# A change to a kernel

A Trainium2 kernel in raw Bass. Each change is traced through the code before it is run; then its result is given, and at the end why.

## The inputs

From the reference program:

~~~python
D_MODEL = 1024
BATCH = 1
SEQ = 256
DEPTH = 2
N_MIXERS = 2
SSM_EXPAND = 2
SSM_D_INNER = SSM_EXPAND * D_MODEL
SSM_HEADDIM = 64
SSM_N_HEADS = SSM_D_INNER // SSM_HEADDIM
SSM_N_GROUPS = 8
SSM_HEADS_PER_GROUP = SSM_N_HEADS // SSM_N_GROUPS
SSM_D_STATE = 128
SSM_CONV_K = 4
SSM_CHUNK = 128
SSM_CONV_DIM = SSM_D_INNER + 2 * SSM_N_GROUPS * SSM_D_STATE
SSM_IN_DIM = SSM_D_INNER + SSM_CONV_DIM + SSM_N_HEADS
ATTN_HEAD_DIM = 64
ATTN_N_HEADS = D_MODEL // (2 * ATTN_HEAD_DIM)
ATTN_V_DIM = 2 * ATTN_HEAD_DIM
ATTN_QKV_DIM = 3 * D_MODEL
ROT_DIM = ATTN_HEAD_DIM // 4
ROPE_THETA = 500000.0
Q_BLOCK = 128
MOE_GROUPS = 4
MOE_EXPERTS_PER_GROUP = 8
MOE_N_EXPERTS = MOE_GROUPS * MOE_EXPERTS_PER_GROUP
MOE_TOP_K = 2
MOE_D_FF = 512
MOE_BLOCK = 128
DEEPNORM_ALPHA = (2 * DEPTH) ** 0.25
DEEPNORM_BETA = (8 * DEPTH) ** -0.25
NORM_EPS = 1e-5
N_SSM_LAYERS = (DEPTH + N_MIXERS - 1) // N_MIXERS
N_ATTN_LAYERS = DEPTH // N_MIXERS
N_META = 16
EXPAND = 2
BLOCK = 128
def setup_inputs(seed=0):
    out = dict(first_inputs(seed))
    for name, value in second_inputs(seed + 1).items():
        if name != "x":
            out[name + "_2"] = value
    return out
def setup_inputs(seed=0):
    import zlib
    import numpy as np
    out = dict(_drawn_inputs(seed))
    spreads = {}
    factors = {'ssm_d': 5.437,
     'ssm_norm_w': 3.256,
     'attn_lam_k2': 3.53,
     'attn_subln_w': 5.825,
     'norm_g_2': 6.636,
     'mla_g_q_lat_2': 8.0,
     'mla_g_kv_lat_2': 8.0,
     'mla_g_qn_2': 8.0,
     'mla_g_kn_2': 8.0,
     'swa_g_qn_2': 8.0,
     'swa_g_kn_2': 8.0,
     'swa_sink_2': 8.0,
     'lru_b_a_2': 64.0,
     'lru_b_x_2': 63.924,
     'lru_conv_b_2': 8.0}
    for name, (base, spread) in spreads.items():
        noise = np.random.default_rng([zlib.crc32(name.encode()), seed]).standard_normal(out[name].shape)
        drawn = base * np.exp(spread * noise) if base else spread * noise
        out[name] = jnp.asarray(drawn.astype(out[name].dtype))
    for name, factor in factors.items():
        out[name] = (out[name] * factor).astype(out[name].dtype)
    return out
~~~

## The kernel

This version passes the check below. Parts that the changes do not touch are left out, as marked.

~~~python
import itertools
import math
from contextlib import ExitStack
import numpy as np
import concourse.bass as bass
from concourse import mybir
ALU = mybir.AluOpType
ACT = mybir.ActivationFunctionType
AXX = mybir.AxisListType.X
F32 = mybir.dt.float32
BF16 = mybir.dt.bfloat16
I32 = mybir.dt.int32
U32 = mybir.dt.uint32
U16 = mybir.dt.uint16
NSLOT = 7
# ... lines 16 to 38 left out
class Sig:
    def __init__(self, sem, keys, after=None):
        self.sem, self.keys, self.raised, self.after = sem, list(keys), 0, after
        at = after.end if after else 0
        self.value = {k: at + i + 1 for i, k in enumerate(self.keys)}
        self.end = at + len(self.keys)
    def __call__(self, *key):
        return self.sem, self.value[key]
    def up(self, *key):
        assert self.keys[self.raised] == key, (self.keys[self.raised], key)
        assert not self.after or self.after.raised == len(self.after.keys)
        self.raised += 1
        return self.sem, 1
class Steps:
    def __init__(self, sem):
        self.sem, self.n = sem, 0
    def __call__(self):
        return self.sem, self.n
    def up(self):
        self.n += 1
        return self.sem, 1
class Banks:
    def __init__(self, banks):
        self.banks, self.i, self.gone, self.at = list(banks), 0, {}, {}
    def take(self, key, gone):
        b = self.banks[self.i % len(self.banks)]
        self.i += 1
        before, self.gone[id(b)], self.at[key] = self.gone.get(id(b)), gone, b
        return b, before
    def hold(self, key):
# ... lines 69 to 74 stand in the diff
    def __getitem__(self, key):
        return self.at[key]
def each(*ranges):
    return list(itertools.product(*ranges))
def bc(ap, axis, n):
    a = ap.unsqueeze(axis)
    s = list(a.shape)
    s[axis] = n
    return a.broadcast_to(s)
def area(t, at, shape):
    n = int(np.prod(shape))
    ap = t[:, at:at + n]
    if len(shape) == 2:
        ap = ap.rearrange("p (a b) -> p a b", a=shape[0])
    elif len(shape) == 3:
        ap = ap.rearrange("p (a b c) -> p a b c", a=shape[0], b=shape[1])
    elif len(shape) == 4:
        ap = ap.rearrange("p (a b c d) -> p a b c d", a=shape[0], b=shape[1], c=shape[2])
    return ap
class Arena:
    def __init__(self, t, size, at=0):
        self.t, self.size, self.at = t, size, at
    def __call__(self, *shape):
        n = int(np.prod(shape))
        assert self.at + n <= self.size, (self.at, n, self.size)
        a = area(self.t, self.at, shape)
        self.at += n
        return a
def build(nc, A, out):
    ctx = ExitStack()
    with ctx:
# ... lines 106 to 109 left out
        def sig(name, *ranges):
            return Sig(sem(name), each(*ranges))
        def then(before, *ranges):
            return Sig(before.sem, each(*ranges), before)
        ps = [ctx.enter_context(nc.psum_tensor(f"ps{i}", [128, 512], F32)) for i in range(8)]
        ring_t = sb("ring", [128, NSLOT, 4096])
# ... lines 116 to 145 left out
        def kview(k, n, n0=0, w=None):
            return lambda v: v[:, 0:k * n].rearrange("p (k n) -> p k n", k=k)[:, :, n0:n0 + (w or n)]
        def src(w, r0, r1, c0, c1):
            return w[r0:r1, c0:c1].rearrange("(k p) n -> p k n", p=128)
        def project(e, bout, lhs, rhs, ks, start=True, stop=True):
            ks = list(ks)
            for k in ks:
                i = e.matmul(bout, lhs(k), rhs(k), start=start and k == ks[0], stop=stop and k == ks[-1])
            return i
        G8, U8, H8 = range(8), range(8), range(8)
        ident_in = sem("ident_in")
        consts, late, ln_in, small_in, stored = sem("consts"), sem("late"), sem("ln_in"), sem("small_in"), sem("stored")
# ... lines 158 to 161 left out
        turned = Sig(sem("turned"), [(s, t, n) for s in ("x0", "m0", "f0", "m1") for t in range(2) for n in range(2)])
        xT_in = Sig(sem("xT_in"), [k for k in turned.keys if k[0] != "x0" or k[2] == 0])
        ln_var, ln_rs = Sig(sem("ln_var"), NORMS), Sig(sem("ln_rs"), NORMS)
        ln_out = Sig(sem("ln_out"), [k + (i,) for k in NORMS for i in range(2)])
# ... lines 166 to 173 left out
        tr_x, mm_cb, xd_in, Bl_in = sig("tr_x", G8), sig("mm_cb", G8), sig("xd_in", G8), sig("Bl_in", G8)
# ... lines 175 to 179 left out
        mm_y, mm_off, yv_in, off_in = sig("mm_y", G8), sig("mm_off", G8), sig("yv_in", G8), sig("off_in", G8)
# ... lines 181 to 193 left out
        last_mm = Sig(sem("last_mm"), [(l, n, t) for l, t, n in each(L2, range(2), range(2))])
# ... lines 195 to 201 left out
        qkv_mm, qkv_in = Sig(sem("qkv_mm"), QKV), Sig(sem("qkv_in"), QKV)
        roped = sig("roped", range(2), range(2))
        TQK = [(0, 0), (0, 1), (1, 0), (1, 1)]
        qkT_mm = Sig(sem("qkT_mm"), [k + (i,) for k in TQK for i in range(2)])
        qkT_in = Sig(sem("qkT_in"), qkT_mm.keys)
# ... lines 207 to 211 left out
        spl_abs, spl_ln = then(dt_abs, range(1)), then(dt_ln, range(1))
        ZR = [(0, 2), (0, 0), (0, 1), (1, 2), (1, 0), (1, 1)]
        z_sq, z_var, z_rs = Sig(y_sq.sem, ZR, y_sq), Sig(y_var.sem, ZR, y_var), Sig(sem("z_rs"), ZR)
        mz_in, mzT_in = then(ygT_in, range(1)), then(cs_in, range(1))
        mx_in = then(mzT_in, range(1))
        z_in = Sig(y_norm.sem, ZR[1:], y_norm)
        z_mm = Sig(tr_y.sem, [k + (n,) for k in ZR for n in range(2 if k[0] or k[1] < 2 else 1)], tr_y)
        zT_in = Sig(gated.sem, [k + (n,) for k in ZR[1:] for n in range(2)], gated)
        lat_mm = Sig(out_mm.sem, each((2, 0, 1), range(2)), out_mm)
        lat_in, lat_m = then(mz_in, range(2), range(2)), then(off_in, (1, 0))
        kp_in, hm_zero = then(dtA_in, range(1)), then(sl_rs, range(1))
        cleared = then(hm_zero, range(1))
        l_sq, l_var, l_rs, l_in = (sig(n, (2, 0, 1)) for n in ("l_sq", "l_var", "l_rs", "l_in"))
        LT = [(0, 0), (0, 1), (0, 2), (1, 0), (1, 1)]
        lT_mm, lT_in = Sig(sem("lT_mm"), LT), Sig(sem("lT_in"), LT)
        eg_mm, eg_in = then(mm_S, range(16)), then(expa_e, range(16))
        PQ = [(u, t) for u in U8 for t in range(2 if 0 < u < 4 else 3)]
        pq_mm, pk_mm = Sig(mm_y.sem, PQ, mm_y), Sig(mm_off.sem, [k for k in PQ if k[0] < 5], mm_off)
        pq_in = Sig(sem("pq_in"), [(u, t) for u in U8 for t in range(2 if u else 3)])
        pk_in = Sig(sem("pk_in"), [k for k in pq_in.keys if k[0] < 5])
        pq_m, pk_m, kp_u = then(dte_d, range(4, 8)), then(e_sub, (4,)), sig("kp_u", range(4))
        NR = [(0, 0), (1, 0)] + [x for u in range(1, 8) for x in ([(0, u), (1, u)] if u <= 4 else [(0, u)])]
        nr_sq, nr_var, nr_rs, nr_in = (Sig(sem(n), NR) for n in ("nr_sq", "nr_var", "nr_rs", "nr_in"))
        TU = [(i, u, j) for i, u in NR for j in range(3 if u < 4 else 2)]
        tu_mm, tu_in = Sig(sem("tu_mm"), TU), Sig(sem("tu_in"), TU)
        es_mm = Sig(mm_seg.sem, [(u, j, t) for u in U8 for j in range(2) for t in range(2 if j else 3)], mm_seg)
        es_exp = then(nega_e, U8, range(2), range(3))
        es_max, sk_exp, ep_in = sig("es_max", U8, range(2)), sig("sk_exp", range(4, 8), range(2)), sig("ep_in", U8, range(2))
        tp_mm = sig("tp_mm", U8, range(2), range(3))
        tp_a = Sig(sem("tp_a"), [(u, j, k) for u in U8 for j in range(2) for k in ((0, 1, 2) if u < 4 else (0, 2))])
        tp_v = Sig(sem("tp_v"), [(u, j, 1) for u in range(4, 8) for j in range(2)])
        ev_mm, ev_in, mv_in = sig("ev_mm", U8, range(2)), sig("ev_in", U8, range(2)), then(acT_in, range(1, 4))
        EO = [(0, 0, t, i) for t in range(2) for i in range(2)] + [(0, 8, 0, 0), (0, 8, 1, 0), (0, 0, 2, 0)] + [
            (0, 8, 0, 1), (0, 8, 1, 1), (0, 8, 2, 0)] + [
            (1, k, t, 0) for k in (0, 8) for t in ((2, 0, 1) if k else range(3))]
# ... lines 247 to 255 stand in the diff
            def __init__(self):
                self.sems = [sem(f"slot{i}") for i in range(NSLOT)] + [rows_in[0]]
                self.arrived, self.gone, self.chunks = [0] * NSLOT + [16 * 3], [None] * (NSLOT + 1), {}
                self.order = list(range(NSLOT + 1))
            def add(self, key, pieces, gone, slots=NSLOT):
                s = next(x for x in self.order if x < slots)
                self.last(s)
                self.arrived[s] += 16 * pieces
                self.chunks[key] = (s, self.arrived[s], self.gone[s])
                self.gone[s] = gone
            def last(self, s):
                self.order.remove(s)
                self.order.append(s)
            def view(self, *key):
                s = self.chunks[key][0]
                return xl[:, :] if s == NSLOT else ring_t[:, s, :]
            def __call__(self, *key):
                s, n, _ = self.chunks[key]
                return self.sems[s], n
            def before(self, *key):
                return self.chunks[key][2]
        ring = Ring()
        AHEAD = [[("qkv", 0, 0), ("qkv", 0, 1), ("qkv", 0, 2), ("qkv", 1, 2)],
                 [("lat", 0), ("lat", 1), ("eg", 0), ("uq", 0)]]
        for g in range(8):
            ring.add(("w", g), 1, mm_z(g))
            if g % 2 == 0:
                ring.add(("BC", g // 2), 1, mm_conv(g + 1, 1))
        for k0 in (0, 8):
            for n in range(2):
                ring.add(("wo", k0, n), 1, out_mm(k0, 1, n))
# ... lines 287 to 298 left out
        ring.gone[NSLOT - 1] = sc_mm(7, 1)
        for x in (NSLOT - 1, ring.chunks["ao", 0][0], ring.chunks["ao", 1][0]):
            ring.last(x)
        ring_moe(1)
        E = NSLOT - 2
        ring.add(("lat", 0), 1, lat_mm(1, 0), E)
        ring.add(("lat", 1), 1, lat_mm(1, 1), E)
        ring.add(("eg", 0), 1, eg_mm(3), E)
        ring.add(("uq", 0), 1, pq_mm(1, 1), E)
        ring.add(("ukv",), 1, pk_mm(3, 1), E)
        ring.add(("uq", 1), 1, pq_mm(3, 1), E)
        ring.add(("eg", 1), 1, eg_mm(7), E)
        ring.add(("eg", 2), 1, eg_mm(11), E)
        ring.add(("sq", 0), 1, pq_mm(5, 2), E)
        ring.add(("skv",), 1, pk_mm(4, 2), E)
        ring.add(("eg", 3), 1, eg_mm(15), E)
        ring.add(("sq", 1), 1, pq_mm(7, 2), E)
        ring.add(("eo", 0, 0), 1, eo_mm(0, 0, 2, 0), E)
        for n, k0 in ((0, 8), (1, 0), (1, 8)):
            ring.add(("eo", n, k0), 1, eo_mm(n, k0, 1 if n and k0 else 2, 0), E)
        for cb in range(8):
            if cb == 0 or cb == 4:
                if cb == 0:
                    ring.add(("ow", 0), 1, og_mm(0, 1), E)
                ring.add(("lru", cb // 4), 1, lr_mm(cb + 3, 7), E)
            if cb < 7:
# ... lines 325 to 331 stand in the diff
        t1, t2 = m(2, 32), m(2, 32)
        ssq, rsg = m(4), m(4)
        m = Arena(work, 7680)
        wdt = m(8, 32)
        zs, cv, cs = m(2, 2, 256), m(4, 256), m(2, 4, 256)
        xdt, xD, yv = m(2, 256), m(2, 256), m(2, 256)
        dec = m(2, 4, 128)
        segr, acT = lnb, zs[0:32, 0, 0, :]
        xde, Bl, S0 = m(256), m(128), m(256)
        m = Arena(small, 704)
        st, mv, rs_ = m(2, 2, 6), m(2, 2), m(2)
        m(2)
        gl, el, mk, wg, rk, oh, tmp = m(2, 8), m(2, 32), m(2, 32), m(2, 32), m(2, 32), m(2, 32), m(2, 32)
        gm, mx, mi, fi, s4 = m(2, 4), m(2, 8), m(2, 8), m(2, 8), m(2, 8)
        mxg, fe = m(2, 8), m(2, 8)
        wres, wtmp = m(2, 32), m(2, 32)
        m = Arena(work, 7680)
        S, SW, SWT = m(2, 2, 128), m(2, 2, 128), m(2, 2, 128)
        Sb = m(512).bitcast(BF16).rearrange("p (i t n) -> p i t n", i=2, t=2)
        xgT, sg, hs, hT = m(2, 8, 256), m(512), m(512), m(4, 128)
        rest = xgT[:, 1].rearrange("p k n -> p (k n)").rearrange("p (t n) -> p t n", t=2)
        ys, hb = area(big, 0, (1024,)), big[:, 1024:4096].bitcast(BF16).rearrange("p (i t n) -> p i t n", i=3, t=2)
        mst = small[:, 696:700]
        gx, hx, hTx = area(big, 2048, (512,)), area(big, 2560, (512,)), area(big, 3072, (4, 128))
        m = Arena(small, 704)
        cosT, sinT, ang, a2 = m(2, 8), m(2, 8), m(2, 8), m(2, 8)
        pf, lp, lam = m(2), m(2), m(4)
        mxs, sums, ss = [m(2, 2), m(2, 2)], [m(2, 2), m(2, 2)], m(4, 2)
        u4 = [m(2, 64) for _ in range(4)]
# ... lines 361 to 388 left out
        yT = area(big, 0, (16, 272))
# ... lines 390 to 397 left out
        ii, aa, tt = ([m(2, 2, 272), m(2, 2, 272)] for _ in range(3))
# ... lines 399 to 405 left out
        ab, eb, ob = Banks(ps), Banks(ps), Banks(ps)
# ... lines 407 to 414 left out
        def tensor_in(e, g, part):
            i = g % 2
            wv = kview(8, 512)(ring.view("w", g))
            wb = kview(8, 512)(ring.view("BC", g // 2))
            half, j = part // 2, part % 2
            if half < 2:
# ... lines 421 to 426 left out
                lw = wv[:, :, 256 + 128 * j:384 + 128 * j] if half == 0 else \
                    wb[:, :, 256 * j + 128 * i:256 * j + 128 * i + 128]
                last = project(e, ps[2 + half][:, j * 256:(j + 1) * 256], lambda k: lw[:, k, :],
# ... lines 430 to 432 left out
            else:
                if j == 0:
                    e.wait_ge(*(zs_in(g - 1) if g else ring("w", 0)))
                last = project(e, ps[7][:, j * 256:(j + 1) * 256], lambda k: xT[:, k, j * 128:(j + 1) * 128],
                               lambda k: wv[:, k, 0:256], range(8))
                if j == 1:
                    last.then_inc(*mm_z.up(g))
        def tensor_scan(e, g, part):
            i = g % 2
            BT, CT = cs[:, i, 2, :], cs[:, i, 3, :]
            if part == 0:
                e.wait_ge(*cs_in(g))
                if g:
                    e.wait_ge(*yv_in(g - 1))
# ... lines 447 to 456 left out
                last.then_inc(*mm_cb.up(g))
            elif part == 1:
                if g == 0:
                    for t in range(2):
                        b = ps[4 + t]
                        e.matmul(b[:, :], identb, negU.rearrange("p a b -> p (a b)"), start=True, stop=True)
                        for hh in range(4):
                            last = e.matmul(b[:, hh * 128:(hh + 1) * 128],
                                            dtA[:, t, hh:hh + 1].broadcast_to([128, 128]),
                                            triu, start=False, stop=True, skip_group_check=True)
# ... lines 467 to 472 left out
            elif part == 2:
                e.wait_ge(*dec_in(g))
                for t in range(2):
                    for hh in range(4):
                        last = e.matmul(ps[0][:, t * 256 + hh * 64:t * 256 + hh * 64 + 64], dec[:, t, hh, :],
                                        xdt[:, t, hh * 64:(hh + 1) * 64], start=True, stop=True)
# ... lines 479 to 490 left out
        def tensor_out(e, k0, t, n):
            if t == 0:
                e.wait_ge(*ring("wo", k0, n))
            if k0 == 0 and n == 0:
                e.wait_ge(*ygT_in(6))
            if k0 == 0 and t == 1:
                e.wait_ge(*(zs_in(7) if n == 0 else dec_d(7, 1)))
            if k0 == 8 and t == 0 and n == 0:
                e.wait_ge(*ygT_in(7))
            wv = kview(8, 512)(ring.view("wo", k0, n))
            project(e, oacc[t][n][:, :], lambda k: ygT[:, k, t * 128:(t + 1) * 128], lambda k: wv[:, k - k0, :],
                    range(k0, k0 + 8), start=k0 == 0, stop=k0 == 8).then_inc(*out_mm.up(k0, t, n))
        def tensor_router(e, l, bank, turn, idle):
# ... lines 504 to 506 left out
            for t in range(2):
# ... lines 508 to 520 left out
                for n in range(2):
                    e.wait_ge(*xT_in(s, t, n))
                    last = project(e, bank[t][:, 0:36], lambda k: xT[:, k, t * 128:(t + 1) * 128],
# ... lines 524 to 566 left out
        def tensor_hidden(e, l, p):
# ... lines 568 to 572 left out
            for name, b, done in (("mg", gate_b, gate_mm), ("mu", up_b, up_mm)):
# ... lines 574 to 577 left out
                for a in range(2):
# ... lines 579 to 581 left out
                    w = kview(8, 512)(ring.view(name, l, p, a))
# ... lines 583 to 594 left out
        def tensor_down(e, l, p):
            e.wait_ge(*hT_in(l, p))
            for n in range(2):
                e.wait_ge(*ring("md", l, p, n))
                w = kview(8, 512)(ring.view("md", l, p, n))
# ... lines 600 to 662 left out
        def tensor_crowded(e, l, i, x):
            xp, xd = Sig(x_pe, X_PE), Sig(x_dve, X_DVE)
            wgv, wuv, wdv = (kview(8, 512)(ring_t[:, n, :]) for n in spare[l])
            e.wait_ge(x_dma, 64)
            for t in range(2):
                for b, wv in ((ps[0], wgv), (ps[1], wuv)):
                    last = project(e, b[:, :], lambda k: xT[:, k, t * 128:(t + 1) * 128], lambda k: wv[:, k, :], range(8))
# ... lines 670 to 675 left out
                for n in range(2):
                    project(e, macc[t][n][:, :], lambda f: hTx[:, f, :], lambda f: wdv[:, 4 * n + f, :],
                            range(4), start=False, stop=False).then_inc(*xp.up(t, f"d{n}"))
        def scalar_crowded(e, l, i, x):
            xp, xd, xa = Sig(x_pe, X_PE), Sig(x_dve, X_DVE), Sig(x_act, X_ACT)
# ... lines 681 to 685 left out
        def vector_crowded(e, l, i, x):
            xp, xd, xa = Sig(x_pe, X_PE), Sig(x_dve, X_DVE), Sig(x_act, X_ACT)
# ... lines 688 to 704 left out
        def tensor_qkv(e, hg, w, t, ks=range(8)):
# ... lines 706 to 711 left out
            wv = kview(8, 512)(ring.view("qkv", hg, w))
            last = project(e, ab["qkv", hg, w, t][:, :], lambda k: xT[:, k, t * 128:(t + 1) * 128],
                           lambda k: wv[:, k, :], ks, start=ks[0] == 0, stop=ks[-1] == 7)
# ... lines 715 to 728 left out
        def tensor_scores(e, hd):
            hg, hh = hd // 4, hd % 4
# ... lines 731 to 741 left out
            for q0, k1 in ((0, 128), (128, 256)):
                for c, b in enumerate(bb):
                    pr = slice(64 * c, 64 * c + 64)
                    last = e.matmul(b[:, q0:q0 + k1], qT[hg][pr, hh, q0:q0 + 128], kT[hg][pr, hh, 0:k1], start=False,
                                    stop=True, skip_group_check=True)
# ... lines 747 to 756 left out
        def tensor_values(e, hd):
            hg, hh = hd // 4, hd % 4
# ... lines 759 to 765 left out
            v = vs_[hg][:, :, hh * 128:(hh + 1) * 128]
# ... lines 767 to 782 left out
        def tensor_attn_out(e, half, t, n):
            if half == 0:
                b, gone = ab.hold(("acc", t, n))
# ... lines 786 to 790 left out
            wv = kview(4, 1024)(ring.view("ao", half))[:, :, n * 512:(n + 1) * 512]
            for hp in range(2):
                e.wait_ge(*oT_in(half, hp))
                k = 4 * half + 2 * hp
                last = project(e, b[:, :], lambda k: oT[:, k, t * 128:(t + 1) * 128], lambda k: wv[:, k % 4, :],
# ... lines 796 to 873 left out
        def tensor_gate(e, n):
# ... lines 875 to 879 left out
            j, wv = n % 4, kview(8, 512)(ring.view("eg", n // 4))
            project(e, b[:, 0:272], lambda k: wv[:, k, j * 128:(j + 1) * 128], lambda k: xT[:, k, 0:272],
# ... lines 882 to 895 left out
        def tensor_rows(e, name, u, wv, cols, evict, evict_m, done):
            for t in range(3):
# ... lines 898 to 900 left out
                if t < 2:
                    last = project(e, b[:, 0:cols], lambda k: xT[:, k, t * 128:(t + 1) * 128], wv, range(8))
                else:
                    last = meta_proj(e, b, lambda k: mzT[:, k, :], wv, range(8), cols)
                last.then_inc(*done.up(u, t))
        def tensor_proj_q(e, u):
            if u < 4:
# ... lines 908 to 911 left out
                wq = kview(3, 768)(ring.view("uq", u // 2))
                for t in range(2):
# ... lines 914 to 916 left out
                    project(e, b[:, 0:384], lambda k: cqT[:, k, t * 128:(t + 1) * 128],
                            lambda k: wq[:, k, (u % 2) * 384:(u % 2) * 384 + 384], range(3)).then_inc(*pq_mm.up(u, t))
                if u == 0:
# ... lines 920 to 924 left out
                    wm = [kview(3, 768)(ring.view("uq", i)) for i in range(2)]
# ... lines 926 to 929 left out
            else:
                if u % 2 == 0:
                    e.wait_ge(*ring("sq", u // 2 - 2))
                wv = kview(8, 512)(ring.view("sq", u // 2 - 2))
                o = (u % 2) * 256
                tensor_rows(e, "pq", u, lambda k: wv[:, k, o:o + 256], 256, pq_in, pq_m, pq_mm)
        def tensor_proj_kv(e, u):
            if u < 4:
# ... lines 938 to 940 left out
                wkv = kview(2, 2048)(ring.view("ukv"))
                for t in range(2):
# ... lines 943 to 945 left out
                    project(e, b[:, :], lambda k: ckT[:, k, t * 128:(t + 1) * 128],
# ... lines 947 to 955 left out
            elif u == 4:
                e.wait_ge(*ring("skv"))
                wv = kview(8, 512)(ring.view("skv"))
                tensor_rows(e, "pk", u, lambda k: wv[:, k, :], 512, pk_in, pk_m, pk_mm)
# ... lines 960 to 1050 left out
        def tensor_even_out(e, n, k0, t, part=None):
            if k0 == 0 and not part:
                b, gone = eb.hold(("eo", n, t))
# ... lines 1054 to 1056 left out
            if t == (2 if n and k0 else 0) and not part:
                e.wait_ge(*ring("eo", n, k0))
                e.wait_ge(*(ev_in(3, 1) if k0 == 0 else ev_in(6, 1)))
            if (n, k0, t, part) in ((0, 8, 0, 1), (1, 8, 2, None)):
                e.wait_ge(*ev_in(7, 1))
            wv = kview(8, 512)(ring.view("eo", n, k0))
            cut = 6 if k0 else 4
            ks = range(8) if part is None else range(cut, 8) if part else range(cut)
            nt = 16 if t == 2 else 128
            first, final = k0 == 0 and ks[0] == 0, k0 == 8 and ks[-1] == 7
            if t == 2:
                last = meta_proj(e, b, lambda k: yT[:, k0 + k, 256:272], lambda k: wv[:, k, :], ks, 512, first, final)
            else:
                last = project(e, b[:, :], lambda k: yT[:, k0 + k, t * 128:t * 128 + nt], lambda k: wv[:, k, :], ks,
                               first, final)
            last.then_inc(*eo_mm.up(n, k0, t, part or 0))
            if k0 == 8 and n == 0 and part != 0:
                eb.give(b, eo_in(n, t))
        def tensor_even(e):
            e.wait_ge(*mzT_in(0))
            for t in (2, 0, 1):
# ... lines 1078 to 1080 left out
                for c, (a0, cols) in enumerate(((0, 512), (512, 192))):
# ... lines 1082 to 1088 left out
                    wv = kview(8, cols)(ring.view("lat", c))
                    if t < 2:
                        for n in range(2):
                            e.wait_ge(*zT_in(0, t, n))
                            last = project(e, b[:, 0:cols], lambda k: xT[:, k, t * 128:(t + 1) * 128],
                                           lambda k: wv[:, k, :], range(4 * n, 4 * n + 4), n == 0, n == 1)
                    else:
                        last = meta_proj(e, b, lambda k: mzT[:, k, :], lambda k: wv[:, k, :], range(8), cols)
# ... lines 1097 to 1161 left out
        def tensor_odd_first(e, name, c0, c1):
            e.wait_ge(*ring("ow", 0))
            wv = kview(8, 512)(ring.view("ow", 0))
            done, gone_in, skip = (oc_mm, oc_in, 0) if name == "oc" else (og_mm, og_in, 16)
            d0 = max(c0, skip)
            for j in range(2):
                if c0 == 0:
# ... lines 1169 to 1172 left out
                last = project(e, eb[name, 0, j][:, d0 - skip:c1 - skip], lambda k: wv[:, k, o:o + 128],
# ... lines 1174 to 1176 left out
        def tensor_odd_conv(e, cb):
            e.wait_ge(*ring("ow", cb))
            wv = kview(8, 512)(ring.view("ow", cb))
            for j in range(2):
                b, gone = eb.take(("oc", cb, j), oc_in(cb, j))
                if gone:
                    e.wait_ge(*gone)
                project(e, b[:, 0:272], lambda k: wv[:, k, j * 128:(j + 1) * 128], lambda k: xT[:, k, 0:272],
                        range(8)).then_inc(*oc_mm.up(cb, j))
        def tensor_odd_gate(e, cb):
            wv = kview(8, 512)(ring.view("ow", cb))
            for j in range(2):
                b, gone = eb.take(("og", cb, j), og_in(cb, j))
                if gone:
                    e.wait_ge(*gone)
                project(e, b[:, 0:256], lambda k: wv[:, k, 256 + j * 128:256 + (j + 1) * 128],
                        lambda k: xT[:, k, 16:272], range(8)).then_inc(*og_mm.up(cb, j))
        def tensor_odd_gates(e, cb):
            if cb % 4 == 0:
                e.wait_ge(*ring("lru", cb // 4))
            wl = ring.view("lru", cb // 4).rearrange("p (a r n e) -> p a r n e", a=2, r=2, n=8)
            e.wait_ge(*oc_in(cb, 1))
            for i, (ki, j, r) in enumerate(each(range(2), range(2), range(2))):
                b, gone = eb.take(("lr", cb, i), lr_in(cb, i))
                if gone:
                    e.wait_ge(*gone)
# ... lines 1203 to 1208 stand in the diff
            tensor_rms(e, 1, 1)
            tensor_odd_first(e, "og", 0, 144)
            eb.give(eb["eo", 1, 1], eo_in(1, 1))
            e.wait_ge(*zT_in(1, 1, 1))
# ... lines 1213 to 1239 stand in the diff
                e.matmul(ps[6][:, 0:128], ones[:, :], ones[:, :], start=True, stop=True)
            e.wait_ge(ident_in, 16)
            for t in range(2):
                e.wait_ge(x_in[t], 16)
                for n in range(2):
                    tensor_turn(e, "x0", t, n, ps[2 * t + n])
            for i in range(5):
                e.matmul(ps[6][:, 0:128], ones[:, :], ones[:, :], start=True, stop=True)
            e.wait_ge(*xT_in("x0", 1, 0))
            e.wait_ge(*xT_v(1))
            tensor_in(e, 0, 0)
            tensor_in(e, 0, 1)
            e.wait_ge(consts, 64)
            for t in range(2):
                last = project(e, ps[4][:, t * 32:t * 32 + 32], lambda k: xT[:, k, t * 128:(t + 1) * 128],
                               lambda k: wdt[:, k, :], range(8))
            last.then_inc(*dt_mm.up(0))
            tensor_in(e, 0, 2)
            tensor_in(e, 0, 3)
            e.wait_ge(*dtA_in(0))
            for t in range(2):
                e.matmul(ps[5][:, t * 32:t * 32 + 32], triu, dtA[:, t, :], start=True, stop=True)
            e.matmul(ps[5][:, 64:96], ones[:, :], dtA[:, 0, :], start=True, stop=True)
            for t in range(2):
                last = e.matmul(ps[6][0:32, t * 128:(t + 1) * 128], dtA[:, t, :], triu, start=True, stop=True)
            last.then_inc(*acum_mm.up(0))
# ... lines 1266 to 1282 left out
            banks = []
            for what in ("lg0", "lg1", "turn0", "turn1"):
# ... lines 1285 to 1287 left out
                banks.append(b)
            tensor_router(e, 1, banks[0:2], banks[2:4], ab["acc", 0, 0])
            rank_b.append(ab["acc", 0, 1])
            count_b.append(banks[3])
# ... lines 1292 to 1314 left out
        def scalar_mamba(e):
# ... lines 1316 to 1333 left out
            for g in range(8):
                e.wait_ge(*mm_cb(g))
# ... lines 1336 to 1511 left out
        def scalar_gate(e, n):
            e.wait_ge(*eg_mm(n))
            e.activation(yT[:, n, :], eb["eg", n][:, 0:272], ACT.Silu).then_inc(*eg_in.up(n))
# ... lines 1515 to 1649 left out
        def scalar_odd_gate(e, cb):
            if cb > 1:
                e.wait_ge(*y_in(cb - 2))
            for j in range(2):
                e.wait_ge(*og_mm(cb, j))
                e.activation(sgt[cb % 2][:, j, 16:272], eb["og", cb, j][:, 0:256], ACT.Silu).then_inc(*og_in.up(cb, j))
        def scalar_root(e, cb):
            e.wait_ge(*sq_in(cb))
            e.activation(tt[cb % 2], tt[cb % 2], ACT.Sqrt).then_inc(*rt_in.up(cb))
        def scalar_odd(e):
            scalar_odd_gate(e, 0)
            for cb in range(8):
                i = cb % 2
                if cb > 1:
                    e.wait_ge(*b_in(cb - 2))
                for x, (ki, j, r) in enumerate(each(range(2), range(2), range(2))):
                    e.wait_ge(*lr_mm(cb, x))
                    e.activation((rr, ii)[ki][i][:, j, r, 16 * r:272], eb["lr", cb, x][:, 16 * r:272], ACT.Sigmoid,
                                 bias=C(("ba", "bx")[ki], 16 * r + 2 * cb + j)).then_inc(*lr_in.up(cb, x))
                e.wait_ge(*lr_in(cb, 3))
                if cb > 1:
                    e.wait_ge(*y_in(cb - 2))
                for dst, scale, done in ((tt[i], spl, lt_in), (aa[i], sp3, la_in)):
                    for j, r in each(range(2), range(2)):
                        at = 16 * r + 2 * cb + j
                        a = e.activation(dst[:, j, r, 16 * r:272], rr[i][:, j, r, 16 * r:272], ACT.Tanh if done is lt_in else ACT.Exp,
                                         scale=scale[:, at:at + 1])
                        a.then_inc(*(done.up(cb) if j and r else as_.up()))
                if cb:
                    scalar_root(e, cb - 1)
# ... lines 1680 to 1690 stand in the diff
            scalar_mixed(e, 0, (ps[1], ps[4]))
            scalar_moe(e, 0)
            scalar_attention(e)
            scalar_mixed(e, 1, (ab["turn0",], ab["turn1",]))
            scalar_moe(e, 1)
            scalar_even(e)
            scalar_odd(e)
        def vector_conv(e, g, half):
            e.wait_ge(*mm_conv(g, half))
            if g:
                e.wait_ge(*cs_in(g - 1))
            for j in range(2):
                blk = 2 * g + j if half == 0 else 16 + 8 * j + g
                b = ps[2 + half][:, j * 256:(j + 1) * 256]
                o = cv[:, 2 * half + j, :]
                e.tensor_scalar(o, b, C("conv_w", 4 * blk + 3), C("conv_b", blk), ALU.mult, ALU.add).then_inc(*vs.up())
                for s in range(1, 4):
                    e.wait_ge(*vs())
                    i = e.scalar_tensor_tensor(out=o[:, s:256], in0=b[:, 0:256 - s], scalar=C("conv_w", 4 * blk + 3 - s),
                                               in1=o[:, s:256], op0=ALU.mult, op1=ALU.add)
                    i.then_inc(*(conv.up(g, half) if j == 1 and s == 3 else vs.up()))
        def vector_mamba(e):
            for t in range(2):
                e.wait_ge(*turned("x0", t, 1))
                e.tensor_copy(xT[:, 4:8, t * 128:(t + 1) * 128],
                              ps[2 * t + 1][:, :].rearrange("p (k t) -> p k t", k=4)).then_inc(*xT_v.up(t))
# ... lines 1717 to 1739 left out
            for g in range(8):
                i, hs_ = g % 2, slice(4 * g, 4 * g + 4)
                x4 = ps[0][:, :].rearrange("p (t h q) -> p t h q", t=2, h=4)
                if g:
                    e.wait_ge(rows_in[g % 2], 16 * ((g + 1) // 2))
                    e.wait_ge(*mm_y(g - 1))
                    for t in range(2):
                        for hh in range(4):
                            a = e.scalar_tensor_tensor(
                                out=dec[:, t, hh, :], in0=segr[:, i, hh * 256 + 128 * t:hh * 256 + 128 * t + 128],
                                scalar=acum[:, t, 4 * g + hh:4 * g + hh + 1], in1=mask, op0=ALU.subtract, op1=ALU.add)
                            a.then_inc(*(dec_d.up(g, t) if hh == 3 else vs.up()))
# ... lines 1752 to 1767 left out
                e.wait_ge(*mm_cb(g))
# ... lines 1769 to 1779 left out
                e.tensor_tensor(yv, ps[0][:, :].rearrange("p (t n) -> p t n", t=2), xD, ALU.add).then_inc(*yv_in.up(g))
# ... lines 1781 to 1785 left out
                e.wait_ge(*yv_in(g))
# ... lines 1787 to 1796 left out
        def vector_residual(e, t, n, acc, done):
            hh = h[:, t, n * 512:(n + 1) * 512]
            e.wait_ge(*done(t, n))
            e.scalar_tensor_tensor(out=hh, in0=hh, scalar=ALPHA, in1=acc[n][:, :], op0=ALU.mult,
# ... lines 1801 to 1953 left out
        C2 = float((np.array([TP - C1], np.float32).view(np.uint32) & np.uint32(0xFFFFF000)).view(np.float32)[0])
# ... lines 1955 to 2068 left out
        def vector_rms_turned(e, s, t):
            gname, nt = ("ng0", "ng1")[s], (128, 128, 16)[t]
            c0 = 128 * t if s == 0 else (16, 144, 0)[t]
            for n in range(2):
                e.wait_ge(*z_mm(s, t, n))
                e.tensor_tensor(xT[:, 4 * n:4 * n + 4, c0:c0 + nt],
# ... lines 2075 to 2155 left out
        def vector_values(e, u, j):
# ... lines 2157 to 2159 left out
            e.tensor_tensor(yT[:, hd, :], yT[:, hd, :], eb["ev", u, j][:, 0:272], ALU.mult).then_inc(*ev_in.up(u, j))
# ... lines 2161 to 2164 left out
        def vector_even_res(e, n, t):
            e.wait_ge(*eo_mm(n, 8, t, 1 if n == 0 and t < 2 else 0))
            hh, b = hrows(t)[:, n * 512:(n + 1) * 512], eb["eo", n, t]
            if t == 2:
                e.wait_ge(late, 80)
            if t < 2:
                e.tensor_tensor(hh, hh, b[:, :], ALU.add).then_inc(*eo_in.up(n, t))
            else:
                vector_meta_sum(e, hh[0:16], hh[0:16], [b[32 * j:32 * j + 16, :] for j in range(4)], eo_in.up(n, t))
# ... lines 2174 to 2274 left out
        def vector_odd_scan(e, cb):
# ... lines 2276 to 2279 left out
            e.wait_ge(*b_in(cb))
            e.wait_ge(*la_in(cb))
            if cb:
                e.wait_ge(*y_in(cb - 1))
            for j in range(2):
                e.tensor_tensor_scan(hf[:, j, 0, :], aa[i][:, j, 0, :], tt[i][:, j, 0, :], 0.0, ALU.mult,
                                     ALU.add).then_inc(*vs.up())
                back = slice(271, 15, -1)
                e.tensor_tensor_scan(hf[:, j, 1, back], aa[i][:, j, 1, back], tt[i][:, j, 1, back], 0.0, ALU.mult,
                                     ALU.add).then_inc(*vs.up())
            e.wait_ge(*vs())
            real = slice(16, 272)
            e.tensor_tensor(hf[:, :, 0, real], hf[:, :, 0, real], hf[:, :, 1, real], ALU.add).then_inc(*vs.up())
            e.wait_ge(*vs())
            e.wait_ge(*og_in(cb, 1))
            e.tensor_tensor(yT[:, 2 * cb:2 * cb + 2, real], hf[:, :, 0, real], sgt[i][:, :, real],
                            ALU.mult).then_inc(*y_in.up(cb))
        def vector_odd(e):
            for x in ii + tt + aa:
                e.memset(x[:, :, 1, 0:16], 0.0).then_inc(*vs.up())
            e.wait_ge(*vs())
            vector_odd_conv(e, 0)
            for cb in range(8):
                if cb < 7:
                    vector_odd_conv(e, cb + 1)
                if cb:
# ... lines 2306 to 2316 stand in the diff
            e.memset(xT[:, :, 256:384], 0.0).then_inc(*zeroed.up("xT"))
            vector_mamba(e)
            e.wait_ge(*z_sq(0, 2))
            e.tensor_scalar(mst[0:16, 0:1], mst[0:16, 0:1], EPS2, None, ALU.add).then_inc(*z_var.up(0, 2))
            for t in range(2):
                vector_ln(e, "m0", t, oacc[t], lambda t, n: out_mm(8, t, n))
            vector_route(e, 0, (ps[0], ps[2]))
            vector_moe(e, 0)
            vector_attention(e)
            for t in range(2):
                vector_ln(e, "m1", t, [ab["acc", t, n] for n in range(2)], lambda t, n: ao_mm(1, t, n))
            vector_route(e, 1, (ab["lg0",], ab["lg1",]))
            vector_moe(e, 1)
            vector_even(e)
            vector_odd(e)
        def pool_rsqrt(e, x, before, done):
            n = halves[:, 0:int(np.prod(x.shape[1:]))]
            if len(x.shape) == 3:
                n = n.rearrange("p (a b) -> p a b", a=x.shape[1])
            e.wait_ge(*before)
            e.tensor_tensor(x, x, n[0:x.shape[0]], ALU.pow).then_inc(*done)
        def gpsimd(e):
            for g in range(8):
                pool_rsqrt(e, rsg[:, 0:2], y_var(g), y_rs.up(g))
            pool_rsqrt(e, mst[0:16, 0:1], z_var(0, 2), z_rs.up(0, 2))
            for t in range(2):
# ... lines 2343 to 2381 left out
        def sync_load(e, w, *key):
            if ring.before(*key):
                e.wait_ge(*ring.before(*key))
            e.dma_start(ring.view(*key)[:, 0:w.shape[-1]], w).then_inc(ring(*key)[0], 16)
# ... lines 2386 to 2396 left out
        def sync(e):
            w0 = kview(8, 512)(ring.view("w", 0))
# ... lines 2399 to 2418 left out
            for k0 in (0, 8):
                for n in range(2):
                    sync_load(e, A["ssm_out"][k0 // 4 + n], "wo", k0, n)
# ... lines 2422 to 2426 left out
            for n in range(2):
                sync_load(e, A["attn_out"][n], "ao", n)
            sync_moe(e, 1)
            sync_load(e, A["w_lat0"], "lat", 0)
            sync_load(e, A["w_lat1"], "lat", 1)
            sync_load(e, A["w_eg"][0], "eg", 0)
            sync_load(e, A["w_uq"][0], "uq", 0)
            sync_crowds(e, 1)
            sync_load(e, A["w_ukv"], "ukv")
            sync_load(e, A["w_uq"][1], "uq", 1)
            sync_load(e, A["w_eg"][1], "eg", 1)
            sync_load(e, A["w_eg"][2], "eg", 2)
            sync_load(e, A["w_sq"][0], "sq", 0)
            sync_load(e, A["w_skv"], "skv")
            sync_load(e, A["w_eg"][3], "eg", 3)
            sync_load(e, A["w_sq"][1], "sq", 1)
            for n in range(2):
                for k0 in (0, 8):
                    sync_load(e, A["even_out"][k0 // 4 + n], "eo", n, k0)
            for cb in range(8):
                if cb == 0:
                    sync_load(e, A["w_odd"][0], "ow", 0)
                if cb % 4 == 0:
                    sync_load(e, A["w_lru"][cb // 4], "lru", cb // 4)
                if cb < 7:
                    sync_load(e, A["w_odd"][cb + 1], "ow", cb + 1)
# ... lines 2453 to 2459 stand in the diff
            tensor(e)
        @block.sync
        def _(e):
            sync(e)
        @block.vector
        def _(e):
            vector(e)
        @block.scalar
        def _(e):
            scalar(e)
        @block.gpsimd
        def _(e):
            gpsimd(e)
def host_layout(I):
    f = np.float32
    D = {}
    c = np.ascontiguousarray
    D["x"] = I["x"]
    p, q = np.arange(128)[:, None], np.arange(128)[None, :]
    D["cF"] = c(np.stack([(p == q), (p <= q), (p < q)], 1).astype(f))
    bits = lambda a: (np.ascontiguousarray(a, dtype=f).view(np.uint32) >> 16).astype(np.uint16)
    cb = np.zeros((128, 8, 128), f)
    cb[:, 0] = p == q
    cb[:, 1:5] = np.where(p > q, NEG, 0.0)[:, None]
    cb[:, 5] = cb[:, 7] = np.where(q > p, NEG, 0.0)
    D["cB"] = bits(cb)
# ... lines 2486 to 2545 left out
    for name, key in (("wg", "moe_w_gate"), ("wu", "moe_w_up")):
        D[name] = I[key].reshape(2, 16, 2, 2, 4, 128, 512).transpose(0, 1, 3, 5, 2, 4, 6).reshape(2, 16, 2, 128, 4096)
# ... lines 2548 to 2575 left out
    I = {k: np.asarray(v) for k, v in inputs.items()}
# ... lines 2577 to 2587 left out
~~~

## The check

Each version is built for the chip and then run in the instruction-level simulator with its race detector on. The run must end, and the outputs must be finite and agree with the reference within bounds. A version can fail by a data race, a semaphore race, a deadlock, NaN or inf, wrong values, a read of memory that it has not written, or a refusal by the build. The simulator fills memory that was never written with NaN and refuses most reads of bytes that still belong to an earlier tile.

## Change 1, to the kernel above

~~~diff
--- before.py
+++ after.py
@@ -69,6 +69,9 @@
         b = self.banks.pop(self.i % len(self.banks))
         self.at[key] = b
         return b, self.gone.get(id(b))
+    def oldest(self, key):
+        self.i %= len(self.banks)
+        return self.hold(key)
     def give(self, b, gone):
         self.banks.append(b)
         self.gone[id(b)] = gone
@@ -247,9 +250,10 @@
         eo_mm = Sig(sem("eo_mm"), EO)
         eo_in = Sig(sem("eo_in"), [(0, 0), (0, 1), (0, 2), (1, 2), (1, 0), (1, 1)])
         oc_mm, og_mm, lr_mm = then(mm_conv, G8, range(2)), then(mm_z, G8, range(2)), then(tr_x, G8, G8)
-        oo_mm = then(mm_cb, (0, 8), range(2), range(2))
+        OUT = ((0, 0, 0, 512), (0, 1, 0, 512), (1, 0, 0, 512), (1, 1, 0, 256), (1, 1, 256, 256))
+        oo_mm = Sig(mm_cb.sem, [(k, n, t, c) for k in (0, 8) for n, t, c, _ in OUT], mm_cb)
         oc_in, sq_in, b_in, y_in = then(conv, G8, range(2)), then(xd_in, G8), then(dec_d, G8), then(dec_in, G8)
-        oo_in = then(yv_in, range(2), range(2))
+        oo_in = Sig(yv_in.sem, [x[0:3] for x in OUT], yv_in)
         og_in, lr_in, lt_in = then(zs_in, G8, range(2)), then(mx_in, G8, G8), then(Bl_in, G8)
         la_in, rt_in, ix_in = then(dec_e, G8), then(S0_in, G8), then(y_rs, G8)
         class Ring:
@@ -325,7 +329,7 @@
                 ring.add(("ow", cb + 1), 1, og_mm(cb + 1, 1), E)
         for k0 in (0, 8):
             for n in range(2):
-                ring.add(("oo", k0, n), 1, oo_mm(k0, n, 1), E)
+                ring.add(("oo", k0, n), 1, oo_mm(k0, n, 1, 256 * n), E)
         ygT = area(big, 0, (16, 256))
         m = Arena(small, 704)
         dt, dtA, acum, nega, expa, dte = m(2, 32), m(2, 32), m(2, 32), m(32), m(2, 32), m(32)
@@ -1203,6 +1207,23 @@
                 c0 = 16 * r
                 e.matmul(b[:, c0:272], wl[:, ki, r, (2 * cb + j) % 8, :], xc[cb % 2][:, j, c0:272], start=True,
                          stop=True).then_inc(*lr_mm.up(cb, i))
+        def tensor_odd_out(e, k0, k1, n):
+            c0 = k0 // 8 * 8
+            e.wait_ge(*ring("oo", c0, n))
+            if n == 0:
+                e.wait_ge(*y_in(k1 // 2 - 1))
+            wv = kview(8, 512)(ring.view("oo", c0, n))
+            for nn, t, c, w in OUT:
+                if nn != n:
+                    continue
+                if k0 == 0:
+                    b, gone = eb.oldest(("oo", n, t, c))
+                    if gone:
+                        e.wait_ge(*gone)
+                last = project(e, eb["oo", n, t, c][:, 0:w], lambda k: yT[:, k, 16 + t * 128:144 + t * 128],
+                               lambda k: wv[:, k - c0, c:c + w], range(k0, k1), start=k0 == 0, stop=k1 == 16)
+                if k0 != 8:
+                    last.then_inc(*oo_mm.up(c0, n, t, c))
         def tensor_odd(e):
             e.wait_ge(*zT_in(1, 0, 1))
             tensor_odd_first(e, "oc", 0, 144)
@@ -1213,27 +1234,16 @@
             tensor_odd_first(e, "oc", 144, 272)
             tensor_odd_first(e, "og", 144, 272)
             for cb in range(8):
+                if cb == 7:
+                    tensor_odd_out(e, 0, 8, 0)
                 tensor_odd_gates(e, cb)
                 if cb < 7:
                     tensor_odd_conv(e, cb + 1)
                     tensor_odd_gate(e, cb + 1)
-            for t in range(2):
+            tensor_odd_out(e, 0, 8, 1)
+            for k0, k1 in ((8, 14), (14, 16)):
                 for n in range(2):
-                    b, gone = eb.hold(("oo", t, n))
-                    if gone:
-                        e.wait_ge(*gone)
-            for k0, k1, ready in ((0, 8, 3), (8, 14, 6), (14, 16, 7)):
-                c0 = k0 // 8 * 8
-                for n in range(2):
-                    e.wait_ge(*ring("oo", c0, n))
-                    wv = kview(8, 512)(ring.view("oo", c0, n))
-                    for t in range(2):
-                        if n == 0 and t == 0:
-                            e.wait_ge(*y_in(ready))
-                        last = project(e, eb["oo", t, n][:, :], lambda k: yT[:, k, 16 + t * 128:144 + t * 128],
-                                       lambda k: wv[:, k - c0, :], range(k0, k1), start=k0 == 0, stop=k1 == 16)
-                        if k0 != 8:
-                            last.then_inc(*oo_mm.up(c0, n, t))
+                    tensor_odd_out(e, k0, k1, n)
         def tensor(e):
             e.wait_ge(*zeroed("ones"))
             for i in range(10):
@@ -1680,11 +1690,10 @@
                 if cb < 7:
                     scalar_odd_gate(e, cb + 1)
             scalar_root(e, 7)
-            for n in range(2):
-                for t in range(2):
-                    e.wait_ge(*oo_in(n, t))
-                    e.dma_start(out[0, t * 128:t * 128 + 128, n * 512:(n + 1) * 512],
-                                h[:, t, n * 512:(n + 1) * 512]).then_inc(stored, 16)
+            for n, t, c, w in OUT:
+                e.wait_ge(*oo_in(n, t, c))
+                e.dma_start(out[0, t * 128:t * 128 + 128, n * 512 + c:n * 512 + c + w],
+                            h[:, t, n * 512 + c:n * 512 + c + w]).then_inc(stored, 16)
         def scalar(e):
             e.dma_start(cF[:, :, :], A["cF"]).then_inc(ident_in, 16)
             scalar_mamba(e)
@@ -2306,11 +2315,10 @@
                     vector_odd_scan(e, cb - 1)
                 vector_odd_square(e, cb)
             vector_odd_scan(e, 7)
-            for n in range(2):
-                for t in range(2):
-                    hh = h[:, t, n * 512:(n + 1) * 512]
-                    e.wait_ge(*oo_mm(8, n, t))
-                    e.tensor_tensor(hh, hh, eb["oo", t, n][:, :], ALU.add).then_inc(*oo_in.up(n, t))
+            for n, t, c, w in OUT:
+                hh = h[:, t, n * 512 + c:n * 512 + c + w]
+                e.wait_ge(*oo_mm(8, n, t, c))
+                e.tensor_tensor(hh, hh, eb["oo", n, t, c][:, 0:w], ALU.add).then_inc(*oo_in.up(n, t, c))
         def vector(e):
             e.memset(ones[:, :], 1.0).then_inc(*zeroed.up("ones"))
             e.memset(halves[:, :], -0.5).then_inc(*vs.up())
@@ -2453,7 +2461,7 @@
             for k0 in (0, 8):
                 for n in range(2):
                     sync_load(e, A["odd_out"][k0 // 4 + n], "oo", k0, n)
-            e.wait_ge(stored, 64)
+            e.wait_ge(stored, 80)
         block = ctx.enter_context(nc.Block())
         @block.tensor
         def _(e):
~~~

### Trace

1. Hunks in order.
- `Banks.oldest`: new method that reduces `self.i` modulo the list length, then calls `hold`.
- `OUT`, `oo_mm`, `oo_in`: five pieces (n, t, c, w) in place of four. Key order changes; the semaphores are still those of `mm_cb` and `yv_in`.
- `ring.add(("oo", k0, n), …)`: the release key becomes `oo_mm(k0, n, 1, 256 * n)`.
- `tensor_odd_out`: new. It touches `eb` banks, `yT`, the ring chunks `oo`, `y_in` and `oo_mm`.
- `tensor_odd`: the (0, 8, n=0) part moves before `tensor_odd_gates(e, 7)`. The other parts follow the loop.
- Scalar output: five DMAs into `out`, one per piece.
- Vector output: five adds into `h`.
- Sync: the wait on `stored` goes from 64 to 80.

2. Keys and raise order. `oo_mm.keys` is (0,0,0,0), (0,0,1,0), (0,1,0,0), (0,1,1,0), (0,1,1,256), then the same with 8 in front.
- Does the tensor code raise them in that order? `tensor_odd_out(e, 0, 8, 0)` raises the first two and `(0, 8, 1)` the next three.
- For `k0 == 8` nothing is raised, by `if k0 != 8`. For `k0 == 14`, `c0 = 14 // 8 * 8 = 8`, so n=0 raises (8,0,0,0), (8,0,1,0) and n=1 raises (8,1,0,0), (8,1,1,0), (8,1,1,256). All ten match the assertion in `Sig.up`.
- The base is `mm_cb` with 8 keys, so the values run 9 to 18.
- `oo_in.keys` is (0,0,0), (0,1,0), (1,0,0), (1,1,0), (1,1,256). The vector loop walks `OUT` in that order.
- The ring keys are `oo_mm(k, 0, 1, 0)` and `oo_mm(k, 1, 1, 256)`. Both exist, and each is the last read of its chunk.

3. Ring slots: can the moved part wait for a load that itself waits for later tensor work?
- Five slots are used in least-recent order: ow0 a, lru0 b, ow1 c, ow2 d, ow3 e, ow4 a, lru1 b, ow5 c, ow6 d, ow7 e, then oo(0,0) a, oo(0,1) b, oo(8,0) c, oo(8,1) d.
- oo(0,0) waits for `og_mm(4, 1)`, which is raised in the cb=3 trip. The sync loads ahead of it wait for signals no later than `lr_mm(3, 7)` (lru1 in slot b) and `og_mm(3, 1)` (ow7 in slot e). At cb == 7 all of these are raised, so the moved wait can be met.
- oo(0,1) waits for `lr_mm(7, 7)`, and it sits behind only oo(0,0) in the sync queue. Its reader, `tensor_odd_out(e, 0, 8, 1)`, comes after `tensor_odd_gates(e, 7)`, which raises that signal. Had n=1 been moved as well, it would have hung; only n=0 moved.
- oo(8,0) waits for `og_mm(5, 1)` and oo(8,1) for `og_mm(6, 1)`, both early.

4. `y_in` waits: `y_in(k1 // 2 - 1)` gives 3, 6, 7 for k1 = 8, 14, 16, the same as the removed list.
- `vector_odd_scan` writes `yT[:, 2 * cb:2 * cb + 2, real]`, so `y_in(3)` covers blocks 0 to 7, `y_in(6)` 0 to 13 and `y_in(7)` 0 to 15. The n=1 parts follow n=0 on the same queue with the same range, so they are covered.
- Can the wait for `y_in(3)` before gates 7 close a cycle? Scan 3 runs in the vector trip cb=4, after conv 5. Conv 5 needs `oc_mm(5, *)`, raised in the tensor trip cb=4. Scan 3 needs `b_in(3)`, hence scalar root 3, which the scalar queue issues at cb=4 after the `lr` reads of 4. All of that needs tensor work only up to gates 4 and conv/gate 5, which is ahead of the wait.
- `y_in(6)` needs scalar root 6, which is issued in scalar trip 7 behind all `lr_mm(7, x)`. The tensor queue raises these before its (8, 14) part, so the order is sound.

5. Banks by hand. Each trip below 7 takes 8 `lr`, 2 `oc` and 2 `og`, 12 in all.
- With eight banks in `eb` at cb == 7, the last eight takes are lr(6,4) to lr(6,7), oc(7,0), oc(7,1), og(7,0), og(7,1). The next index is therefore lr(6,4). The give lines of some even banks are left out; at worst that alters which bank comes next, since `hold` returns that bank's own release.
- `oldest` pops index i, and the next call pops the same index, which now names lr(6,5). If i was 7, the second call gives 7 % 7 = 0, the next in the circle. Six banks remain.
- Gates 7: lr(7,0) to lr(7,5) take lr(6,6), lr(6,7), oc(7,0), oc(7,1), og(7,0), og(7,1). lr(7,6) and lr(7,7) take the banks of lr(7,0) and lr(7,1). `i % len` continues round the shortened list.
- The last two wait for `lr_in(7, 0)` and `lr_in(7, 1)`. The scalar engine reads them one at a time after `lr_mm(7, 0)` and `lr_mm(7, 1)`, which are raised earlier, so no knot forms.

6. Deeper test of lr(7,4): it waits for `og_in(7, 0)`.
- `scalar_odd_gate(7)` is issued at the end of scalar trip 6 and first waits for `y_in(5)`. Scan 5 is in vector trip 6, behind conv 7, and needs root 5, which scalar trip 6 issues before the gate.
- Conv 7 needs `oc_mm(7, *)` from the tensor trip 6. None of this needs gates 7, so the wait is met.
- The three later holds reach lr(7,2), lr(7,3), lr(7,4), with releases `lr_in(7, 2)` to `lr_in(7, 4)`. These are plain evictions with nothing behind them.

7. Accumulation. Does any piece share a bank? Each has its own key `("oo", n, t, c)` and its own popped bank, five held and three left, and `take` never hands out a popped one.
- The first matmul on each uses `start=k0 == 0`. The Trainium skill's PSUM page says such a matmul clears the written-bits of its whole bank, which here touches no other group.
- Parts 0–8, 8–14 and 14–16 then accumulate without start, and `stop` is set at k1 == 16. Interleaving between held banks is harmless.
- Pieces of width 256 use columns 0:256 in both the write `[:, 0:w]` and the vector read `[:, 0:w]`. The weights are `wv[:, k - c0, c:c + w]`; for k from 14, k - 8 is 6 and 7, in range.

8. Vector adds and collisions. The vector engine waits for `oo_mm(8, n, t, c)`, raised on the last matmul of that piece, so reads of bank (0,0,0) run beside tensor writes to other banks only. The operands are one SBUF input, one PSUM input and an SBUF output, and the skill's PSUM page allows one PSUM tensor input.

The `h` slices are 512, 512, 512, 256 and 256 columns, disjoint and complete.

9. Stores. Each DMA waits for its `oo_in` key. Columns `n * 512 + c` run 0, 0, 512, 512, 768 with rows by t, so all 256 × 1024 outputs are covered once. Five DMAs at 16 make 80, the number sync waits for; the skill's DMA page says only the full count means the data landed, and 80 is every increment.

The old 64 equalled four DMAs, so `stored` has no other contributor in the printed code.

10. Removed waits. The old block held four banks, each with its `gone` wait. The new function waits per bank at the first touch, before `project`. The ring waits are repeated in every call. No reader of the three-part `oo_mm` keys remains in the printed lines.

11. Weighing. No cycle, shared bank, wrong key or uncounted store was found. The riskiest access is the early matmul into two banks before gates 7. It is closed by `e.wait_ge(*gone)` for the bank, `e.wait_ge(*y_in(k1 // 2 - 1))` for `yT` and `ring("oo", 0, 0)`, whose release is `og_mm(4, 1)`. The forecast is that the check is passed, with the left-out lines as the remaining doubt.

Verdict before the run: it passes the check (chance of passing: 93 in 100).

### Result

The version passed the check. It also gave the right result on a Trainium2 chip.

## Why change 1 passed

A near version failed with a data race:

~~~text
PsumBankConflict: PSUM bank conflict (core 0): DVE READ(ps0) and the earlier PE WRITE(ps0) both use PSUM bank 0, partitions 0-31, and nothing orders them: the earlier instruction is PE instruction #5008 and engine DVE is only synchronized with PE instructions through #5006.
Prior Instruction I-6926 :  PE Matmult out=[dt.float32@ps0_set+256:[[512, 128], [1, 256]]] in=[dt.float32@ring_set+16128:[[28672, 128], [1, 256]], dt.float32@big_set+4224:[[4352, 128], [1, 128]]] start_tensor_calc=False stop_tensor_calc=True tile_size=(128, 128) tile_position=(0, 0)  update:S[mm_cb]++1
[cut]
~~~

From that version to this one (the hunks that bear on the fault; one other is left out):

~~~diff
--- before.py
+++ after.py
@@ -251,8 +251,8 @@
         eo_in = Sig(sem("eo_in"), [(0, 0), (0, 1), (0, 2), (1, 2), (1, 0), (1, 1)])
         oc_mm, og_mm, lr_mm = then(mm_conv, G8, range(2)), then(mm_z, G8, range(2)), then(tr_x, G8, G8)
-        oo_mm, oo_half = then(mm_cb, (0, 8), range(2), range(2)), sig("oo_half", range(1))
+        OUT = ((0, 0, 0, 512), (0, 1, 0, 512), (1, 0, 0, 512), (1, 1, 0, 256), (1, 1, 256, 256))
+        oo_mm = Sig(mm_cb.sem, [(k, n, t, c) for k in (0, 8) for n, t, c, _ in OUT], mm_cb)
         oc_in, sq_in, b_in, y_in = then(conv, G8, range(2)), then(xd_in, G8), then(dec_d, G8), then(dec_in, G8)
-        oo_in = Sig(yv_in.sem, [(0, 0, 0), (0, 1, 0), (1, 0, 0), (1, 1, 0), (1, 1, 256)], yv_in)
-        OUT = ((0, 0, 0, 512), (0, 1, 0, 512), (1, 0, 0, 512), (1, 1, 0, 256), (1, 1, 256, 256))
+        oo_in = Sig(yv_in.sem, [x[0:3] for x in OUT], yv_in)
         og_in, lr_in, lt_in = then(zs_in, G8, range(2)), then(mx_in, G8, G8), then(Bl_in, G8)
         la_in, rt_in, ix_in = then(dec_e, G8), then(S0_in, G8), then(y_rs, G8)
@@ -1214,22 +1214,15 @@
                 e.wait_ge(*y_in(k1 // 2 - 1))
             wv = kview(8, 512)(ring.view("oo", c0, n))
-            for t in range(2):
+            for nn, t, c, w in OUT:
+                if nn != n:
+                    continue
                 if k0 == 0:
-                    b, gone = eb.oldest(("oo", t, n))
+                    b, gone = eb.oldest(("oo", n, t, c))
                     if gone:
                         e.wait_ge(*gone)
-                b, y = eb["oo", t, n], lambda k: yT[:, k, 16 + t * 128:144 + t * 128]
-                if k1 == 16 and n and t:
-                    for c in (0, 256):
-                        for k in range(k0, k1):
-                            last = e.matmul(b[:, c:c + 256], y(k), wv[:, k - c0, c:c + 256], start=False, stop=True,
-                                            skip_group_check=True)
-                        if c == 0:
-                            last.then_inc(*oo_half.up(0))
-                else:
-                    last = project(e, b[:, :], y, lambda k: wv[:, k - c0, :], range(k0, k1), start=k0 == 0,
-                                   stop=k1 == (14 if n and t else 16))
+                last = project(e, eb["oo", n, t, c][:, 0:w], lambda k: yT[:, k, 16 + t * 128:144 + t * 128],
+                               lambda k: wv[:, k - c0, c:c + w], range(k0, k1), start=k0 == 0, stop=k1 == 16)
                 if k0 != 8:
-                    last.then_inc(*oo_mm.up(c0, n, t))
+                    last.then_inc(*oo_mm.up(c0, n, t, c))
         def tensor_odd(e):
             e.wait_ge(*zT_in(1, 0, 1))
@@ -2325,6 +2318,6 @@
             for n, t, c, w in OUT:
                 hh = h[:, t, n * 512 + c:n * 512 + c + w]
-                e.wait_ge(*(oo_half(0) if w == 256 and c == 0 else oo_mm(8, n, t)))
-                e.tensor_tensor(hh, hh, eb["oo", t, n][:, c:c + w], ALU.add).then_inc(*oo_in.up(n, t, c))
+                e.wait_ge(*oo_mm(8, n, t, c))
+                e.tensor_tensor(hh, hh, eb["oo", n, t, c][:, 0:w], ALU.add).then_inc(*oo_in.up(n, t, c))
         def vector(e):
             e.memset(ones[:, :], 1.0).then_inc(*zeroed.up("ones"))
~~~

The easiest place to break is the last block, n=1, t=1, whose add is split so that vector work can start while TensorE still multiplies.

In the near version both halves lay in one bank. The vector read of `eb["oo", t, n][:, c:c + w]` for c=0 waited only for `oo_half(0)`, raised after the c=0 matmuls. The k=14 and k=15 matmuls for c=256 then still wrote columns 256 to 511 of that bank. The message shows this: the PE write is at `ps0_set+256`, 256 columns wide, and raises `mm_cb`. It is #5008, while DVE is synchronized only through #5006. Two matmuls after #5006 fit k=14 and k=15 of the second half. The DVE instruction is not printed, but the second-half add waits for the `mm_cb` raise that #5008 itself makes, so the read is the first-half add.

The message counts the conflict by bank and partitions; the skill's PSUM page likewise says TensorE and VectorE must not use one bank and quadrant at once, disjoint columns included.

This version gives each piece its own key and bank: `b, gone = eb.oldest(("oo", n, t, c))` pops one per entry of `OUT`. The add waits for `oo_mm(8, n, t, c)`, raised by that piece's last matmul. The c=0 add therefore runs beside writes to another bank only.

The trace in hindsight. Step 7 decided it: five pieces, five popped banks, three left; step 8 drew the consequence for the vector reads, naming bank (0,0,0) rather than the split pair.

Step 1 slips in "Key order changes": the keys of `oo_mm` and `oo_in` keep their order and gain `c` and one entry (two in `oo_mm`, one for each k); only the `eb` key is turned round, from `("oo", t, n)` to `("oo", n, t, c)`. The slot walk, the values 9 to 18, the bank walk and the 80 hold on recount.

Step 5 assumed eight banks in `eb`, with some give lines left out. Steps 4 and 6 tied `b_in` to the scalar roots through unprinted lines. The passing run settles that the bank holds, the moved wait on `y_in(3)` and the slot order do not hang under the simulator. The chip result was right in its own run.

To carry over. When an output add is split so that VectorE starts while TensorE finishes the rest, check that each half has its own PSUM bank and its own completion signal, since disjoint columns of one bank still conflict.
